# A change to a kernel

A Trainium2 kernel in raw Bass. Each change is traced through the code before it is run; then its result is given, and at the end why.

## The inputs

From the reference program:

~~~python
D_MODEL = 1024
BATCH = 1
SEQ = 256
DEPTH = 1
CHUNK = 64
Q_BLOCK = 128
NORM_EPS = 1e-6
MLA_HEADS = 8
MLA_Q_RANK = 384
MLA_KV_RANK = 256
MLA_NOPE = 64
MLA_ROPE = 32
MLA_QK_DIM = MLA_NOPE + MLA_ROPE
MLA_V = 64
ROPE_THETA = 10000.0
FOX_HEADS = 8
FOX_HEAD_DIM = 64
FOX_WIDTH = FOX_HEADS * FOX_HEAD_DIM
SSM_HEADS = 16
SSM_HEAD_DIM = 64
SSM_INNER = SSM_HEADS * SSM_HEAD_DIM
SSM_GROUPS = 2
SSM_STATE = 128
SSM_CONV = 4
SSM_XBC = SSM_INNER + 2 * SSM_GROUPS * SSM_STATE
D_FF = 2816
FFN_CONV = 3
N_BRANCH = 3
MLA_OUT = MLA_HEADS * MLA_V
MLA_IN = MLA_Q_RANK + MLA_KV_RANK + MLA_ROPE
FOX_IN = 3 * FOX_WIDTH + FOX_HEADS
SSM_IN = SSM_INNER + SSM_XBC + SSM_HEADS
GATE_IN = N_BRANCH * D_MODEL
D_IN = MLA_IN + FOX_IN + SSM_IN + GATE_IN
DEPTH_2 = 2
HEAD_DIM = 64
N_SB_HEADS = 12
SB_WIDTH = N_SB_HEADS * HEAD_DIM
N_MEM_HEADS = 4
MEM_WIDTH = N_MEM_HEADS * HEAD_DIM
MEM_TOKENS = 256
MIX_WIDTH = SB_WIDTH + MEM_WIDTH
POOL_WINDOWS = (2, 4, 8, 16)
SB_BLOCK = 128
def setup_inputs(seed=0):
    out = dict(first_inputs(seed))
    for name, value in second_inputs(seed + 1).items():
        if name != "x":
            out[name + "_2"] = value
    return out
def setup_inputs(seed=0):
    import zlib
    import numpy as np
    out = dict(_drawn_inputs(seed))
    spreads = {}
    factors = {'norm_mix_g': 3.321,
     'b_gate': 8.0,
     'mla_q_norm_g': 8.0,
     'mla_kv_norm_g': 8.0,
     'mla_q_gain': 8.0,
     'mla_k_gain': 8.0,
     'fox_q_gain': 8.0,
     'fox_k_gain': 8.0,
     'ssm_conv_b': 7.439,
     'ssm_D': 45.055,
     'ssm_norm_g': 5.024,
     'norm_ffn_g': 3.937,
     'ffn_conv_b': 8.0,
     'mem_norm_2': 8.0,
     'a_norm_mix_2': 3.907,
     'a_scale_2': 3.93,
     'a_w_mem_kv_2': 2.728,
     'a_norm_ffn_2': 3.438,
     'kv_norm_2': 14.472,
     'b_norm_mix_2': 8.0,
     'b_w_mem_kv_2': 2.925,
     'b_norm_ffn_2': 10.427}
    for name, (base, spread) in spreads.items():
        noise = np.random.default_rng([zlib.crc32(name.encode()), seed]).standard_normal(out[name].shape)
        drawn = base * np.exp(spread * noise) if base else spread * noise
        out[name] = __import__('jax').numpy.asarray(drawn.astype(out[name].dtype))
    for name, factor in factors.items():
        out[name] = (out[name] * factor).astype(out[name].dtype)
    return out
~~~

## The kernel

This version passes the check below. Parts that the changes do not touch are left out, as marked.

~~~python
from collections import Counter
from contextlib import ExitStack
import numpy as np
import concourse.bass as bass
from concourse import mybir
ALU = mybir.AluOpType
ACT = mybir.ActivationFunctionType
AX_X = mybir.AxisListType.X
F32 = mybir.dt.float32
I32 = mybir.dt.int32
F32R = mybir.dt.float32r
P = 128
S = 256
TT = S // P
DM = 1024
KC = DM // P
EPS = 1e-6
NEG = -1e30
MLA_QR, MLA_KVR, NOPE, ROPE = 384, 256, 64, 32
QK = NOPE + ROPE
MLA_IN = MLA_QR + MLA_KVR + ROPE
FOX_W = 512
SSM_IN_W = 1024
SSM_XBC = 1536
N_XBC = SSM_XBC // P
SSM_H = 16
FOX_H = 8
FF = 2816
NFF = FF // P
O_FOX = MLA_IN
O_F = O_FOX + 3 * FOX_W
O_Z = O_F + FOX_H
O_XBC = O_Z + SSM_IN_W
O_DT = O_XBC + SSM_XBC
O_GATE = O_DT + SSM_H
SB_W = 768
# ... lines 37 to 42 stand in the diff
SC_MLA = float(QK) ** -0.5
SC64 = 0.125
def constants():
    at, parts = {}, []
    a = np.arange(P)
    row, col = a[:, None], a[None, :]
    one = np.ones((P, P), np.float32)
    zero = 0 * one
# ... lines 51 to 58 stand in the diff
    put("le_ones", np.concatenate([le, one], 1))
    put("gt_ones_gt", np.concatenate([gt, one, gt], 1))
# ... lines 61 to 72 left out
    inv = (1.0 / (np.float32(10000.0) ** (np.arange(0, ROPE, 2, dtype=np.float32) / np.float32(ROPE))))
    f = np.zeros((P, 1), np.float32)
# ... lines 75 to 83 stand in the diff
    first = np.concatenate(parts, 1)
    put("suffix", np.concatenate([-(row >= col).astype(np.float32), -one], 1))
# ... lines 86 to 92 left out
def parameters(i):
    at, parts = {}, []
    def put(name, m):
        at[name] = sum(x.shape[1] for x in parts)
        parts.append(m)
# ... lines 98 to 113 left out
    rows = np.concatenate([i["fox_b_f"][0], i["ssm_dt_bias"][0]] * 2)
    put("fdt_bias", np.broadcast_to(rows, (P, rows.size)))
    put("A_log", np.broadcast_to(np.tile(i["ssm_A_log"][0], 2), (P, 2 * SSM_H)))
    return at, np.concatenate(parts, 1)
def load_of(w, cols, kp=P):
    m = w[:, cols]
    k = m.shape[0] // kp
    m = m.reshape(k, kp, m.shape[1]).transpose(1, 0, 2).reshape(kp, -1)
    return np.pad(m, ((0, P - kp), (0, 0)))
def cut(w, first, last, step):
    return np.stack([load_of(w, slice(c, c + step)) for c in range(first, last, step)])
# ... lines 125 to 134 stand in the diff
    w["ukv"] = load_of(i["mla_w_ukv"][0], slice(None))[None]
    w["xbc"] = cut(w_in, O_XBC, O_DT, 256)
# ... lines 137 to 164 left out
def load_key(stage, i):
    if stage in ("uk", "uv"):
# ... lines 167 to 169 left out
    if stage == "uq":
        return "uq", i // 2
# ... lines 172 to 178 stand in the diff
        return [(k, name, i) for i in range(4) for k in ("sq", "ns")] + [("nm", name)]
    def late(name, groups):
        per = len(groups) // 4
        out = []
        for i in range(4):
            out += groups[per * i:per * i + per] + [("sq", name, i)]
            if i:
                out.insert(len(out) - 1 - (per > 1), ("ns", name, i - 1))
# ... lines 187 to 203 stand in the diff
        for t in range(n + 2):
# ... lines 205 to 212 left out
    first = [("g", "xbc", n) for n in range(6)] + [("g", "z", n) for n in range(2)]
# ... lines 214 to 217 left out
    rest = [(("g", "gate", n), ("g", "brm", n))[m] for n in range(4) for m in (0, 1)]
# ... lines 219 to 239 left out
    st += late("ffnb", [("g", "outb", n) for n in range(4)]) + [("nm", "ffnb"), ("ffn", "b")]
    st += late("last", down("b")) + [("ns", "last", 3), ("nm", "last")]
# ... lines 242 to 248 stand in the diff
def number(steps):
    group, load, last, s_use, t_use, o_use, normed, split = {}, {}, {}, {}, {}, {}, {}, {}
    g = l = ns = nt = no = nn = 0
    def one(stage, i):
# ... lines 253 to 264 left out
    for s in steps:
# ... lines 266 to 281 left out
        if s[0] == "nm":
            normed[s[1]] = nn
            nn += NORMS[s[1]][3]
# ... lines 285 to 291 stand in the diff
    ends, count = [], 0
# ... lines 293 to 303 left out
def split_before():
    at = {}
    for n, key in BY_SPLIT.items():
        g = LAST[BY_SPLIT[n - 2]] if n >= 2 else -1
        before = BY_LOAD.get(LOAD[key] - RING)
        if before is not None and before not in SPLITS:
            g = max(g, min(LAST[before] + 2, GROUP_OF[key] - 1))
        assert g <= GROUP_OF[key]
        at.setdefault(g, []).append(key)
    return at
GROUP_OF = {}
for _k, _g in GROUP.items():
    for _key in ([(_k[0], 2 * _k[1])] if _k[0][:4] == "down" else []) + [load_key(*_k)]:
# ... lines 317 to 323 stand in the diff
    if behind:
        return late
    return [key for key in SPLIT_AT.get(g, []) if key not in late]
def build(nc, cst_at, par_at, x_in, mem_in, pos_in, cst_in, cst2_in, par_in, w, out):
    with ExitStack() as ctx:
        def sb(name, shape, dt=F32):
            return ctx.enter_context(nc.sbuf_tensor(name, shape, dt))
        def sem(name):
            return ctx.enter_context(nc.semaphore(name))
# ... lines 333 to 335 left out
        cst = sb("cst", [P, cst_in.shape[1]])
        par = sb("par", [P, par_in.shape[1]])
        x = sb("x", [P, KC, S])
        xh = sb("xh", [P, KC, S], F32R)
        xl = sb("xl", [P, KC, S], F32R)
        sqr = sb("sqr", [P, 4 * S])
        lnv = sb("lnv", [P, 2 * S])
        rstd = sb("rstd", [P, 2 * S])
        mk = sb("mk", [P, 2, 2, S])
        mvv = sb("mvv", [P, 2, TT, S])
        fdt = sb("fdt", [P, 4, 48])
# ... lines 347 to 355 left out
        st = sb("st", [P, 2, 8])
        acc = sb("acc", [P, 2, 2 * S])
        sg = sb("sg", [P, 2, 2 * S])
        def zone():
            z = ExitStack()
            return z, lambda name, shape, dt=F32: z.enter_context(nc.sbuf_tensor(name, shape, dt))
        z, zb = zone()
        merged = zb("merged", [P, KC, S])
        vals = zb("vals", [P, 2, TT, FOX_W])
        fv = vals[:, 0, :, :]
        mv = vals[:, 1, :, :]
        fqk = zb("fqk", [P, 8, S])
        mqk = zb("mqk", [P, 16, S])
        xbc = zb("xbc", [P, N_XBC, S])
        mem = zb("mem", [P, KC, S])
# ... lines 371 to 373 left out
        pos = sg[:, 0, :].bitcast(I32)
        trig = merged[:, 0:4, :].rearrange("p (a c) t -> p a (c t)", a=2)
        tg = merged[:, 4:8, :].rearrange("p (a c) t -> p a (c t)", a=2)
        cqkv = xbc[:, 0:5, :]
# ... lines 378 to 380 left out
        xtok = fqk[:, :, :].rearrange("p (t c) s -> p t (c s)", t=2)
        yssm = mqk[:, 0:8, :]
# ... lines 383 to 388 stand in the diff
        z.close()
        z, zb = zone()
# ... lines 391 to 393 left out
        z, zb = zone()
# ... lines 395 to 403 left out
        z, zb = zone()
        pooled = zb("pooled", [P, 8, S])
        mixa = zb("mixa", [P, 8, S])
# ... lines 407 to 410 left out
        banks = [ctx.enter_context(nc.psum_tensor(f"bank{b}", [P, 512], F32)) for b in range(RING)]
# ... lines 412 to 414 left out
        const_in = sem("const_in")
        x_here = [sem(f"x_here{i}") for i in range(4)]
        mem_here, pos_here = sem("mem_here"), sem("pos_here")
        landed = [sem(f"landed{b}") for b in range(RING)]
        grouped = sem("grouped")
        evacuated = [sem(f"evacuated{b}") for b in range(RING)]
# ... lines 421 to 423 left out
        squared, rstd_ready, normed = sem("squared"), sem("rstd_ready"), sem("normed")
# ... lines 425 to 428 left out
        angles, trig_ready = sem("angles"), sem("trig_ready")
# ... lines 430 to 432 left out
        roped = sem("roped")
        decay_ready = sem("decay_ready")
        masked, exped, probs = sem("masked"), sem("exped"), sem("probs")
        headed = sem("headed")
        lin, tanhed, finished = sem("lin"), sem("tanhed"), sem("finished")
        merged_s = sem("merged_s")
        merged_hi, merged_lo = sem("merged_hi"), sem("merged_lo")
        pooled_s = sem("pooled_s")
        up_lin, up_silu, up_hid = sem("up_lin"), sem("up_silu"), sem("up_hid")
# ... lines 442 to 447 stand in the diff
        cst2_here = sem("cst2_here")
        tapped = sem("tapped")
        stored = sem("stored")
        padded = sem("padded")
        def C(name, a=0, b=None):
            o, n = cst_at[name]
            which = cst
            if o >= cst.shape[1]:
                which, o = cst2, o - cst.shape[1]
            return which[:, o + a:o + (n if b is None else b)]
        def Cp(name, p0, p1, a=0, b=None):
            o, n = cst_at[name]
            return cst[p0:p1, o + a:o + (n if b is None else b)]
        def Pm(name, c=0, p0=0, p1=P):
            o = par_at[name] + c
            return par[p0:p1, o:o + 1]
# ... lines 464 to 466 left out
        def flat(ap):
            return ap.rearrange("p a b -> p (a b)")
# ... lines 469 to 487 left out
        def head_io(k, h):
# ... lines 489 to 500 left out
            to = mixm[:, c, :] if k == "mema" else mix_sb[:, 6 + c, :]
            return (qma_ if k == "mema" else qm)[hp:hp + 64, c, :], mk[hp:hp + 64, layer, c, :], mvv[:, layer, :, vs], to
# ... lines 503 to 508 stand in the diff
        def sums_bank(name):
            return Tb if name == "ssm" else Sb[S_USE["nm", name] % 2]
# ... lines 511 to 516 left out
            return (t[:, bass.ds(j, 1), :].rearrange("p o t -> p (o t)") for t in (hid_hi, hid_lo))
# ... lines 518 to 526 stand in the diff
            done = set()
            def load(key):
                n = LOAD[key]
                src = w["ukv" if key[0] == "ukv" else key[0]][key[1]]
                if n >= RING:
                    before = BY_LOAD[n - RING]
                    sp.wait_ge(*((lo_ready, SPLITS[before] + 1) if before in SPLITS else used(before)))
                sp.dma_start(ring[:, n % RING, 0:src.shape[-1]], src).then_inc(landed[n % RING], 16)
            def ffn_loads(name):
# ... lines 536 to 539 left out
                with sp.Fori(1, NFF // RING) as it:
                    for u in range(RING):
                        sp.wait_ge(lo_ready, it * RING + (q0 + u - RING + 1))
                        sp.dma_start(ring[:, (n0 + u) % RING, :],
                                     src[bass.ds(it * RING + u, 1), :, :].rearrange("o p n -> (o p) n"))\
                          .then_inc(landed[(n0 + u) % RING], 16)
# ... lines 546 to 552 stand in the diff
                    for k in ([(s[1], 2 * s[2])] if s[1][:4] == "down" else []) + [key]:
# ... lines 554 to 556 left out
                elif s[0] == "ffn":
                    ffn_loads(s[1])
                    if s[1] == "1":
                        sp.wait_ge(normed, NORMED["ffn1"] + 4)
                        sp.dma_start(cst2[:, :], cst2_in).then_inc(cst2_here, 16)
# ... lines 562 to 566 left out
        def _(pe):
# ... lines 568 to 578 left out
            def have(stage, i):
                g = GROUP[stage, i]
                pe.wait_ge(evacuated[g % RING], g // RING + 1)
# ... lines 582 to 585 left out
            def split_parts(key):
                pe.wait_ge(lo_ready, SPLITS[key] + 1)
                q = SPLITS[key] % 2
                return w_hi[:, q, :], w_lo[:, q, :]
            def three(out, w_of, x_of, ks, wait=None, stationary=True, whole=True):
                for k in ks:
                    if wait is not None:
                        pe.wait_ge(*wait(k))
                    for a, b in ((0, 0), (0, 1), (1, 0)):
                        lhs, rhs = w_of(a, k), x_of(b, k)
                        if not stationary:
                            lhs, rhs = rhs, lhs
                        last = mm(out, lhs, rhs, start=(k == 0 and (a, b) == (0, 0)),
                                  stop=(whole and k == ks[-1] and (a, b) == (1, 0)))
                return last
            def feature3(stage, i, wide, parts, first=None, xs=None):
                xs = xs or (xh, xl)
                W = split_parts(load_key(stage, i))
                b = banks[GROUP[stage, i] % RING]
                for m, (c0, width) in enumerate(parts):
                    last = three(b[0:width, m * S:m * S + S],
                                 lambda a, k: W[a][:, k * wide + c0:k * wide + c0 + width],
                                 lambda a, k: xs[a][:, k, :], range(KC), first if m == 0 else None)
                return last
# ... lines 610 to 634 left out
            def after(norm):
# ... lines 636 to 641 stand in the diff
            def group(stage, i):
                g = GROUP[stage, i]
# ... lines 644 to 646 left out
                    pe.wait_ge(landed[u % RING], 16 * (u // RING + 1))
# ... lines 648 to 659 stand in the diff
                    base = FFN_BASE[stage[4]]
                    hidden = lambda k: (up_hid, base + k + 1)
                    for half in range(2):
                        parts = split_parts((stage, 2 * i + half))
# ... lines 664 to 754 left out
            def total_sums(s):
                _, name, i = s
                if i != 3:
                    return
                if name != "ssm":
                    s_bank(("nm", name))
                n["totals"] += 1
                if name == "last":
                    pe.wait_ge(sq_added, 3 * n["totals"] - 1)
                    b = sums_bank(name)[:, 0:S]
                    for c in range(2):
                        mm(b, C("ones"), total[:, c * S:(c + 1) * S], start=(c == 0), stop=False)
                    pe.wait_ge(sq_part, 4 * n["totals"])
                    for c in range(2):
                        last = mm(b, C("ones"), sqr[:, (2 + c) * S:(3 + c) * S], start=False, stop=(c == 1))
                    last.then_inc(s_done, 1)
                    return
                pe.wait_ge(sq_added, 3 * n["totals"])
                product(sums_bank(name)[:, 0:S], [(C("ones"), total[:, c * S:(c + 1) * S]) for c in range(2)])\
                    .then_inc(s_done, 1)
# ... lines 775 to 885 left out
            for s in STEPS:
# ... lines 887 to 906 left out
                elif s[0] == "xt":
                    b = t_bank(s)
                    pe.wait_ge(finished, 6)
                    for j in range(4):
                        last = nc.tensor.transpose(b[:, j * P:(j + 1) * P],
                                                   xbc[:, 2 * s[1] + j // 2, (j % 2) * P:(j % 2 + 1) * P], C("ident"))
# ... lines 913 to 919 stand in the diff
                    last.then_inc(t_done, 1)
                elif s[0] == "rt":
                    b = t_bank(s)
                    pe.wait_ge(rstd_ready, NORM_AT["mixb"] + 1)
# ... lines 924 to 933 left out
        def _(act):
# ... lines 935 to 938 left out
            def own(ins):
                n["seq"] += 1
                ins.then_inc(act_seq, 1)
                act.wait_ge(act_seq, n["seq"])
            def got(stage, i):
                g = GROUP[stage, i]
                act.wait_ge(grouped, g + 1)
                return banks[g % RING], evacuated[g % RING]
            def high(raw, q, wait_landed, wait_used=None):
                act.wait_ge(*wait_landed)
                if wait_used is not None:
# ... lines 950 to 958 stand in the diff
                if (stage, i) == ("brs", 3):
                    merged_high(2)
                    merged_high(3)
                if stage != "xbc":
# ... lines 963 to 976 stand in the diff
                            last = A(v_sb[:, tt, i * S:(i + 1) * S], b[:, tt * S:(tt + 1) * S], ACT.Identity,
                                     bias=C("zero"), scale=rT[:, tt:tt + 1])
                        last.then_inc(free, 1)
                        return
                    if stage in ("fv", "uv"):
# ... lines 982 to 989 stand in the diff
                elif stage in ("xbc", "z", "gate"):
                    b, free = got(stage, i)
# ... lines 992 to 1011 left out
                    elif stage == "z":
                        A(sg[:, r, :], b[:, :], ACT.Tanh, bias=C("zero"), scale=0.5)
                        A(flat(zs[:, 2 * i:2 * i + 2, :]), b[:, :], ACT.Identity, bias=C("zero"), scale=0.5)\
                            .then_inc(free, 1)
                    else:
                        for m in range(2):
                            c = 2 * i + m
                            to = sg[:, r, m * S:(m + 1) * S] if i < 8 else gates3[:, c - 16, :]
                            last = A(to, b[:, m * S:(m + 1) * S], ACT.Tanh, bias=halves[:, c:c + 1], scale=0.5)
                        last.then_inc(free, 1)
# ... lines 1022 to 1027 stand in the diff
                    return [(summed, 2 * i + 2)]
                if name == "cq":
# ... lines 1030 to 1047 left out
            def squares(name, i=None):
                ch, p, _, _ = NORMS[name]
                src, _, _ = norm_io(name)
                if i == 0 and name in ("ssm", "mixa", "mixb", "last"):
# ... lines 1052 to 1058 stand in the diff
                        last.then_inc(xh_ready, 1)
                if name in SMALL:
                    m = SMALL.index(name)
                    if m == 0:
                        act.wait_ge(normed, n["normed"])
                    elif m >= 2:
                        act.wait_ge(s_done, S_USE["nm", SMALL[m - 2]] + 1)
                    A(sqr[0:p, m % 2 * 2 * S:(m % 2 + 1) * 2 * S].rearrange("p (c t) -> p c t", c=ch), src[:, :, :],
                      ACT.Square, bias=Cp("zero", 0, p)).then_inc(squared, 1)
# ... lines 1068 to 1085 left out
                if i == 3:
                    n["wide"] += 1
                    for g, norm in LAST_PAIR.items():
                        if norm == name:
# ... lines 1090 to 1097 stand in the diff
                if NORM_AT[name]:
                    act.wait_ge(rstd_ready, NORM_AT[name])
                cols = 2 * S if name in SMALL else S
                A(lnv[0:p, 0:cols], sums_bank(name)[0:p, 0:cols], ACT.Ln, bias=Cp("eps", 0, p),
                  scale=1.0 / width).then_inc(s_free[u % 2], 1)
                if n["normed"]:
# ... lines 1104 to 1116 stand in the diff
                u = S_USE["A", k, h]
                b = Sb[u % 2]
                if k == "ssd":
# ... lines 1120 to 1123 left out
                    A(pr[:, r, 0:384], b[:, 0:384], ACT.Exp, bias=C("zero")).then_inc(s_free[u % 2], 1)
# ... lines 1125 to 1206 left out
            act.wait_ge(const_in, 32)
            A(expA[:, :], par[:, par_at["A_log"]:par_at["A_log"] + 2 * SSM_H], ACT.Exp, bias=C("zero"))\
                .then_inc(small_ready, 1)
# ... lines 1210 to 1217 stand in the diff
                elif s[0] == "ffn":
# ... lines 1219 to 1248 left out
        def _(dve):
            n = Counter()
            V = nc.vector
            stt = V.scalar_tensor_tensor
            def own(ins):
                n["seq"] += 1
                ins.then_inc(dve_seq, 1)
                dve.wait_ge(dve_seq, n["seq"])
            def got(stage, i):
                g = GROUP[stage, i]
                dve.wait_ge(grouped, g + 1)
                return banks[g % RING], evacuated[g % RING]
            def copied(stage, i):
                g = GROUP[stage, i]
                dve.wait_ge(evacuated[g % RING], g // RING + 1)
            def low(raw, q, it, count):
                for m, (a, e) in enumerate(halves_of(raw.shape[-1])):
# ... lines 1266 to 1280 stand in the diff
                dve.wait_ge(t_free, use)
                yf_ = y.rearrange("p (t c) -> p t c", t=2)[:, :, 0:FOX_H]
                own(V.tensor_scalar(yf_, yf_, -1.0, None, ALU.mult))
                stt(e, y, -1.0, y, ALU.mult, ALU.max).then_inc(f_y, 1)
                dve.wait_ge(f_e, 1)
                V.tensor_scalar(u, e, 1.0, None, ALU.add).then_inc(f_u, 1)
# ... lines 1287 to 1291 left out
                V.tensor_scalar(logf[:, :, 0:FOX_H], y3[:, :, 0:FOX_H], -1.0, None, ALU.mult)
# ... lines 1293 to 1304 stand in the diff
                    float((np.array([turn - t1], np.float32).view(np.uint32) & np.uint32(0xFFFFF000))
# ... lines 1306 to 1324 stand in the diff
                                flat(merged_h[:, 2 * i:2 * i + 2, :]), ALU.subtract).then_inc(merged_lo, 1)
            def factor(wide, p=P):
                return rstd[0:p, 0:S].unsqueeze(1).to_broadcast([p, 2, wide])
            def group(stage, i):
                if stage != "xbc" and (stage, i) != ("brs", 3):
# ... lines 1330 to 1335 stand in the diff
                    V.tensor_copy(mqk[0:p, c:c + 2, :], b[0:p, :].rearrange("p (a t) -> p a t", a=2)).then_inc(free, 1)
                    return
                if stage in ("qma", "qmb", "kk", "qq", "pool"):
                    b, free = got(stage, i)
# ... lines 1340 to 1342 left out
                    to = padu[0:POOL_C, 0, :, 16:16 + S] if whole is None else whole[:, c:c + 2, :]
                    if stage == "pool":
                        if i == 0:
                            dve.wait_ge(padded, 1)
                        else:
# ... lines 1348 to 1357 stand in the diff
                    dve.wait_ge(lin, i + 1)
# ... lines 1359 to 1378 left out
                elif stage in ("brm", "brf", "brs"):
# ... lines 1380 to 1395 left out
                    if stage != "brf":
                        ins = V.tensor_tensor(pair(merged, i), pair(merged, i), prod[:, :], ALU.add)
# ... lines 1398 to 1429 left out
                elif stage == "wg":
                    b, free = got(stage, i)
# ... lines 1432 to 1435 left out
                    last.then_inc(free, 1)
            def low_parts(name, i):
                if name not in LATE:
# ... lines 1439 to 1445 stand in the diff
                    last.then_inc(normed, 1)
                if i == 3:
                    for g, norm in LAST_PAIR.items():
                        if norm == name:
                            splits(g, behind=True)
            def add_squares(name, i):
# ... lines 1452 to 1460 left out
                V.tensor_tensor(total[:, :], sqr[:, 0:2 * S] if i == 1 else total[:, :],
# ... lines 1462 to 1469 stand in the diff
                ch, p, _, ops = NORMS[name]
                if ops == 1:
                    stt(flat(src), flat(src), Pm(gain, 0, 0, p), rstd[0:p, :], ALU.mult, ALU.mult)\
                        .then_inc(normed, 1)
# ... lines 1474 to 1476 left out
                if name == "last":
                    for i in range(4):
                        dve.wait_ge(gained, i + 1)
# ... lines 1480 to 1504 stand in the diff
                u = S_USE["A", k, h]
# ... lines 1506 to 1610 left out
            dve.wait_ge(const_in, 32)
# ... lines 1612 to 1615 left out
            for s in STEPS:
# ... lines 1617 to 1629 stand in the diff
                elif s[0] == "nm":
                    norm_apply(s)
                elif s[0] == "rope":
# ... lines 1633 to 1636 left out
                    rows = slice(NOPE, QK)
# ... lines 1638 to 1657 left out
        def _(pool):
            n = Counter()
            Q = nc.gpsimd
            def decays(s):
                _, k, h = s
# ... lines 1663 to 1669 stand in the diff
                    pool.wait_ge(s_done, S_USE["A", k, h - 2] + 1 if h >= 2 else S_USE["A", "fox", FOX_H - 2 + h] + 1)
# ... lines 1671 to 1675 left out
            def up(j, u, it):
# ... lines 1677 to 1700 left out
    cst_at, cst, cst2 = constants()
# ... lines 1702 to 1714 left out
    got = r.results[0]["out_0"]
    return got.reshape(P, KC, S).transpose(2, 1, 0).reshape(1, S, DM)
~~~

## The check

Each version is built for the chip and then run in the instruction-level simulator with its race detector on. The run must end, and the outputs must be finite and agree with the reference within bounds. A version can fail by a data race, a semaphore race, a deadlock, NaN or inf, wrong values, a read of memory that it has not written, or a refusal by the build. The simulator fills memory that was never written with NaN and refuses most reads of bytes that still belong to an earlier tile.

## Change 1, to the kernel above

~~~diff
--- before.py
+++ after.py
@@ -37,6 +37,7 @@
 POOL_C = 96
 WINDOWS = (2, 4, 8, 16)
 RING = 4
+EARLY = P + 3
 SLOT = KC * 2 * P
 HALF = NFF // 2
 UQ_W = 8 * QK
@@ -51,8 +52,11 @@
     def put(name, m):
         at[name] = (sum(x.shape[1] for x in parts), m.shape[1])
         parts.append(np.asarray(m, np.float32))
+    put("ones", one)
+    put("eps", np.full((P, 1), EPS))
+    put("one", np.ones((P, 1)))
+    put("zero", np.zeros((P, 1)))
     put("ident", row == col)
-    put("ones", one)
     put("blk", (row // 64) == (col // 64))
     le = (row <= col).astype(np.float32)
     gt = (row > col).astype(np.float32)
@@ -75,9 +79,6 @@
     f[NOPE:NOPE + h, 0] = inv
     f[NOPE + h:NOPE + ROPE, 0] = inv
     put("inv", f)
-    put("eps", np.full((P, 1), EPS))
-    put("one", np.ones((P, 1)))
-    put("zero", np.zeros((P, 1)))
     t = np.arange(16)
     for w in WINDOWS:
         put(f"cnt{w}", np.broadcast_to(1.0 / np.minimum(t + 1, w).astype(np.float32), (P, 16)))
@@ -125,10 +126,9 @@
 def weights(i):
     w_in = i["w_in"][0]
     w = {}
-    w["fdt"] = load_of(np.concatenate([w_in[:, O_F:O_Z], w_in[:, O_DT:O_GATE]], 1), slice(0, 24))[None]
     w["min"] = cut(w_in, 0, 512, 256)
-    w["min2"] = load_of(np.concatenate([w_in[:, 512:640], np.zeros((DM, NOPE), w_in.dtype),
-                                        w_in[:, 640:MLA_IN]], 1), slice(None))[None]
+    w["min2"] = load_of(np.concatenate([w_in[:, 512:640], w_in[:, O_F:O_Z], w_in[:, O_DT:O_GATE],
+                                        np.zeros((DM, NOPE - 24), w_in.dtype), w_in[:, 640:MLA_IN]], 1), slice(None))[None]
     w["fqk"] = cut(w_in, O_FOX, O_FOX + 2 * FOX_W, 256)
     w["fv"] = cut(w_in, O_FOX + 2 * FOX_W, O_F, 256)
     w["uq"] = cut(i["mla_w_uq"][0], 0, UQ_W, UQ_W // 2)
@@ -172,7 +172,7 @@
     if stage[:4] == "down":
         return stage, 2 * i + 1
     return stage, i
-SPLIT = ("fdt", "min", "min2", "fqk", "fv", "xbc", "z", "gate", "brs", "out1", "qma", "pool",
+SPLIT = ("min", "min2", "fqk", "fv", "xbc", "z", "gate", "brs", "out1", "qma", "pool",
          "kk", "kv", "qq", "qmb")
 def order():
     def norm(name):
@@ -187,17 +187,23 @@
         return out
     def down(n):
         return [("g", f"down{n}", c) for c in range(KC)]
-    st = norm("x1") + [("g", "fdt", 0)]
-    st += [("g", "min", 0), ("ft",)] + norm("mem") + [("g", "min", 1), ("g", "min2", 0)]
-    st += [("g", "memkv", 0), ("trig",)] + [("g", "memkv", n) for n in range(1, 4)]
-    st += [("sq", "cq"), ("g", "fqk", 0), ("nm", "cq"), ("sq", "ckv"), ("g", "fqk", 1), ("nm", "ckv")]
-    st += [("sq", "f0"), ("g", "fqk", 2), ("nm", "f0"), ("sq", "f1"), ("g", "fqk", 3), ("nm", "f1")]
-    st += [("sq", "f2"), ("g", "fv", 0), ("nm", "f2"), ("sq", "f3"), ("g", "fv", 1), ("nm", "f3")]
-    up = [("g", "uq", n) for n in range(4)] + [("g", "uk", n) for n in range(4)]
-    up += [("g", "uv", 0), ("g", "uv", 1)]
-    for t, g in enumerate(up):
-        st += [g] + ([("sq", f"m{t}")] if t < 8 else []) + ([("nm", f"m{t - 1}")] if 1 <= t <= 8 else [])
-        st += [("rope", t - 2)] if t >= 2 else []
+    st = [("raw", i) for i in range(4)] + [("first", 0)] + [("sq", "x1", i) for i in range(4)]
+    st += [("first", 1), ("ns", "x1", 0), ("nm", "x1"), ("again", 0), ("again", 1), ("g", "min", 0)]
+    st += [("again", 2), ("again", 3), ("g", "min", 1), ("g", "min2", 0), ("ft",)]
+    st += [("sq", "cq"), ("g", "fqk", 0), ("nm", "cq"), ("trig", 0), ("sq", "ckv"), ("g", "fqk", 1), ("nm", "ckv")]
+    st += [("trig", 1)] + [("sq", "mem", i) for i in range(4)] + [("g", "fqk", 2), ("trig", 2)]
+    st += [("ns", "mem", 0), ("ns", "mem", 3), ("nm", "mem")]
+    dense = [("fqk", 3), ("fv", 0), ("fv", 1), ("memkv", 0), ("memkv", 1), ("memkv", 2)]
+    for t in range(4):
+        st += [("sq", f"f{t}"), ("g", "uq", t), ("nm", f"f{t}"), ("sq", f"m{t}")]
+        st += [("rope", t - 1)] if t else [("trig", 3)]
+        st += [("g", *dense[t]), ("nm", f"m{t}")] + ([] if t else [("sin",)])
+    for t in range(4):
+        st += [("g", "uk", t), ("sq", f"m{4 + t}"), ("rope", 3 + t)]
+        st += [("g", *dense[4 + t])] if t < 2 else [("g", "uv", 0), ("g", "uv", 1)] if t == 3 else []
+        st += [("g", "memkv", 3)] if t == 3 else []
+        st += [("nm", f"m{4 + t}")]
+    st += [("rope", 7)]
     def ticks(heads, fill):
         n = len(heads)
         out = [("G", *heads[0])]
@@ -242,7 +248,7 @@
     return st
 STEPS = order()
 WIDE = {"x1": 4, "mem": 8, "ssm": 4, "ffn1": 4, "mixa": 4, "ffna": 4, "mixb": 8, "ffnb": 4, "last": 4}
-LATE = ("ssm", "ffn1", "mixa", "ffna", "mixb", "ffnb")
+LATE = ("x1", "ssm", "ffn1", "mixa", "ffna", "mixb", "ffnb")
 NORMS = {k: (8, P, DM, n) for k, n in WIDE.items()}
 NORMS |= {"cq": (3, P, MLA_QR, 3), "ckv": (2, P, MLA_KVR, 2)}
 NORMS |= {f"f{n}": (2, P, 64, 1) for n in range(4)} | {f"m{n}": (2, QK, QK, 1) for n in range(8)}
@@ -285,7 +291,7 @@
     return group, load, last, s_use, t_use, o_use, normed, split
 NORM_AT = {s[1]: n for n, s in enumerate(s for s in STEPS if s[0] == "nm")}
 FFN_BASE = {"1": 0, "a": NFF, "b": 2 * NFF}
-SMALL = [f"f{n}" for n in range(4)] + [f"m{n}" for n in range(8)]
+SMALL = [s[1] for s in STEPS if s[0] == "nm" and s[1][1:].isdigit() and s[1] != "x1"]
 SOFTMAX = ("fox", "mla", "mema", "memb")
 GROUP, LOAD, LAST, S_USE, T_USE, O_USE, NORMED, SPLITS = number(STEPS)
 def tanh_uses(steps):
@@ -317,7 +323,7 @@
         GROUP_OF.setdefault(_key, _g)
 SPLIT_AT = split_before()
 LAST_PAIR = {max(GROUP[t[1:]] for t in STEPS[n - 2:n] if t[0] == "g"): s[1] for n, s in enumerate(STEPS)
-             if s[0] == "sq" and s[1] in LATE and s[1] != "ssm" and s[2] == 3}
+             if s[0] == "sq" and s[1] in LATE and s[1] not in ("ssm", "x1") and s[2] == 3}
 def split_at(g, behind=None):
     late = [key for key in SPLIT_AT.get(g, []) if LAST[BY_SPLIT[SPLITS[key] - 2]] == g
             and BY_SPLIT[SPLITS[key] - 2] not in HALVES] if g in LAST_PAIR else []
@@ -383,6 +389,11 @@
         gates3 = mqk[:, 8:16, :]
         z.close()
         z, zb = zone()
+        zb("hole0", [P, 3 * KC, S])
+        xrh = zb("xrh", [P, KC, S], F32R)
+        xrl = zb("xrl", [P, KC, S], F32R)
+        z.close()
+        z, zb = zone()
         zb("hole1", [P, KC, S])
         merged_h = zb("merged_h", [P, KC, S], F32R)
         merged_l = zb("merged_l", [P, KC, S], F32R)
@@ -442,6 +453,8 @@
         hi_ready, lo_ready = sem("hi_ready"), sem("lo_ready")
         half_done = sem("half_done")
         gained = sem("gained")
+        again_t, again_hi, again_lo = sem("again_t"), sem("again_hi"), sem("again_lo")
+        rest_in = sem("rest_in")
         sq_part, sq_added = sem("sq_part"), sem("sq_added")
         t_ready, xh_ready = sem("t_ready"), sem("xh_ready")
         hid_t, hid_high = sem("hid_t"), sem("hid_high")
@@ -503,6 +516,8 @@
         def split_to(name):
             if name == "mixb":
                 return [("kv_norm_2", xn2h, xn2l), ("b_norm_mix_2", xh, xl)]
+            if name == "x1":
+                return [("norm_mix_g", xrh, xrl)]
             return [(norm_io(name)[2], xh, xl)]
         def used(key):
             return (half_done, HALVES[key] + 1) if key in HALVES else (grouped, LAST[key] + 1)
@@ -518,9 +533,8 @@
         block = ctx.enter_context(nc.Block())
         @block.sync
         def _(sp):
-            sp.dma_start(pos[NOPE:QK, :], pos_in).then_inc(pos_here, 16)
+            sp.dma_start(cst[:, 0:EARLY], cst_in[:, 0:EARLY]).then_inc(const_in, 16)
             sp.dma_start(par[:, :], par_in).then_inc(const_in, 16)
-            sp.dma_start(cst[:, :], cst_in).then_inc(const_in, 16)
             for i in range(4):
                 sp.dma_start(flat(x[:, 2 * i:2 * i + 2, :]), x_in[:, i * 2 * S:(i + 1) * 2 * S])\
                   .then_inc(x_here[i], 16)
@@ -546,7 +560,10 @@
                 for j in range(NFF // RING * RING, NFF):
                     load((stage, j))
             for s in STEPS:
-                if s == ("sq", "mem", 0):
+                if s == ("ft",):
+                    sp.dma_start(cst[:, EARLY:], cst_in[:, EARLY:]).then_inc(rest_in, 16)
+                    sp.dma_start(pos[NOPE:QK, :], pos_in).then_inc(pos_here, 16)
+                elif s == ("sq", "cq"):
                     sp.dma_start(flat(mem[:, :, :]), mem_in).then_inc(mem_here, 16)
                 elif s[0] == "g":
                     key = load_key(*s[1:])
@@ -636,6 +653,8 @@
                 if norm == "mixb":
                     return lambda k: (normed, NORMED[norm] + k // 2 * 2 + 1)
                 by = 1 if norm in ("mem", "cq", "ckv") else 2
+                if norm == "again":
+                    return lambda k: (again_lo, k // 2 + 1)
                 return lambda k: (normed, NORMED[norm] + k // by + 1)
             two = [(0, P, 0), (P, P, 0)]
             two3 = [(0, P), (P, P)]
@@ -648,12 +667,21 @@
                 if g >= RING:
                     pe.wait_ge(evacuated[g % RING], g // RING)
                 W = ring[:, u % RING, :]
-                if stage == "fdt":
-                    last = feature3(stage, i, 24, [(0, 24)], after("x1"))
-                elif stage in ("min", "fqk", "xbc", "z", "gate"):
-                    last = feature3(stage, i, 256, two3)
+                raw = (xrh, xrl)
+                if (stage, i) == ("min", 0):
+                    parts = split_parts((stage, i))
+                    for m in range(2):
+                        last = three(banks[g % RING][:, m * S:m * S + S],
+                                     lambda a, k: parts[a][:, k * 256 + m * P:k * 256 + (m + 1) * P],
+                                     lambda a, k: raw[a][:, k, :], range(KC), after("x1") if m == 0 else None)
+                        if m == 0:
+                            total_sums(("ns", "x1", 3))
+                elif stage == "min":
+                    last = feature3(stage, i, 256, two3, None, raw)
+                elif stage in ( "fqk", "xbc", "z", "gate"):
+                    last = feature3(stage, i, 256, two3, after("again") if (stage, i) == ("fqk", 0) else None)
                 elif stage == "min2":
-                    last = feature3(stage, i, P + QK, [(0, P), (P, QK)])
+                    last = feature3(stage, i, P + QK, [(0, P), (P, QK)], None, raw)
                 elif stage == "fv":
                     last = token3(stage, i, 256)
                 elif stage[:4] == "down":
@@ -913,7 +941,8 @@
                     last.then_inc(t_done, 1)
                 elif s[0] == "ft":
                     b = t_bank(s)
-                    have("fdt", 0)
+                    have("min2", 0)
+                    pe.wait_ge(rest_in, 16)
                     for tt in range(TT):
                         last = nc.tensor.transpose(b[:, tt * 24:(tt + 1) * 24], acc[0:24, 0, tt * P:(tt + 1) * P],
                                                    Cp("ident", 0, 24, 0, 24))
@@ -950,9 +979,11 @@
                     act.wait_ge(*wait_used)
                 for a, e in halves_of(raw.shape[-1]):
                     A(w_hi[:, q % 2, a:e], raw[:, a:e], ACT.Copy).then_inc(hi_ready, 1)
-            def splits(g, behind=None):
+            def splits(g, behind=None, only=None):
                 for key in split_at(g, behind):
                     u, q = LOAD[key], SPLITS[key]
+                    if only not in (None, q):
+                        continue
                     high(ring[:, u % RING, 0:w[key[0]].shape[-1]], q, (landed[u % RING], 16 * (u // RING + 1)),
                          used(BY_SPLIT[q - 2]) if q >= 2 else None)
             def group(stage, i):
@@ -963,14 +994,14 @@
                     splits(GROUP[stage, i])
                 if stage == "brs" and 1 <= i <= 2:
                     merged_high(i - 1)
-                copies = {"min", "min2", "fqk", "fv", "uv", "memkv", "kv"}
+                copies = {"min2", "fqk", "fv", "uv", "memkv", "kv"}
                 if stage in copies:
                     b, free = got(stage, i)
                     pair = b[:, :].rearrange("p (a t) -> p a t", a=2)
                     if stage == "min2":
-                        kr = b[NOPE:QK, S:2 * S].unsqueeze(1).to_broadcast([ROPE, 8, S])
-                        A(cqkv[:, 4, :], b[:, 0:S], ACT.Copy)
-                        A(mqk[NOPE:QK, 8:16, :], kr, ACT.Copy).then_inc(free, 1)
+                        act.wait_ge(free, GROUP[stage, i] // RING + 1)
+                        kr = mqk[NOPE:QK, 8, :].unsqueeze(1).to_broadcast([ROPE, 7, S])
+                        own(A(mqk[NOPE:QK, 9:16, :], kr, ACT.Copy))
                         return
                     if stage == "kv":
                         for tt in range(TT):
@@ -982,8 +1013,6 @@
                         to = {"fv": fv, "uv": mv}[stage][:, :, i * S:(i + 1) * S]
                     elif stage == "memkv":
                         to = mk[:, i // 2, :, :] if i % 2 == 0 else mvv[:, i // 2, :, :]
-                    elif stage == "min":
-                        to = cqkv[:, 2 * i:2 * i + 2, :]
                     elif stage == "fqk":
                         to = fqk[:, 2 * i:2 * i + 2, :]
                     A(to, pair, ACT.Copy).then_inc(free, 1)
@@ -1022,6 +1051,8 @@
             def input_ready(name, i):
                 if name == "x1":
                     return [(x_here[i], 16)]
+                if name == "mem" and i == 0:
+                    return [(mem_here, 16), (again_lo, 4)]
                 if name == "mem":
                     return [(mem_here, 16)]
                 if name == "ssm":
@@ -1052,7 +1083,7 @@
                     exp_and_ln()
                 for wait in input_ready(name, i):
                     act.wait_ge(*wait)
-                if name in LATE:
+                if name in LATE and name != "x1":
                     for gain, hi, _ in split_to(name):
                         for c in (2 * i, 2 * i + 1):
                             last = A(hi[:, c, :], src[:, c, :], ACT.Identity, bias=C("zero"), scale=Pm(gain, c))
@@ -1090,8 +1121,6 @@
                             splits(g, behind=True)
             def norm_rstd(s):
                 name = s[1]
-                if name == "x1":
-                    splits(-1)
                 ch, p, width, _ = NORMS[name]
                 u = S_USE[s]
                 act.wait_ge(s_done, u + 1)
@@ -1104,13 +1133,20 @@
                     act.wait_ge(normed, n["normed"])
                 n["normed"] += NORMS[name][3]
                 act.wait_ge(s_free[u % 2], u // 2 + 1)
+                if name == "cq":
+                    act.wait_ge(again_t, 4)
+                    act.wait_ge(evacuated[GROUP["min2", 0] % RING], GROUP["min2", 0] // RING + 1)
                 A(rstd[0:p, 0:cols], lnv[0:p, 0:cols], ACT.Exp, bias=Cp("zero", 0, p), scale=-0.5)\
                     .then_inc(rstd_ready, 1)
-                if name == "x1":
-                    for i in range(4):
-                        act.wait_ge(t_ready, i + 1)
-                        A(flat(xh[:, 2 * i:2 * i + 2, :]), sqr[:, i % 2 * 2 * S:(i % 2 + 1) * 2 * S], ACT.Copy)\
-                            .then_inc(xh_ready, 1)
+            def raw_high(i):
+                act.wait_ge(x_here[i], 16)
+                for c in (2 * i, 2 * i + 1):
+                    last = A(xrh[:, c, :], x[:, c, :], ACT.Identity, bias=C("zero"), scale=Pm("norm_mix_g", c))
+                last.then_inc(xh_ready, 1)
+            def again_high(i):
+                act.wait_ge(again_t, i + 1)
+                A(flat(xh[:, 2 * i:2 * i + 2, :]), sqr[:, i % 2 * 2 * S:(i % 2 + 1) * 2 * S], ACT.Copy)\
+                    .then_inc(again_hi, 1)
             def head_exp(s):
                 _, k, h = s
                 r = h % 2
@@ -1210,8 +1246,14 @@
             for s in STEPS:
                 if s[0] == "g":
                     group(*s[1:])
-                elif s[0] == "trig":
-                    act.wait_ge(angles, 1)
+                elif s[0] == "raw":
+                    raw_high(s[1])
+                elif s[0] == "first":
+                    splits(-1, only=s[1])
+                elif s[0] == "again":
+                    again_high(s[1])
+                elif s[0] == "sin":
+                    act.wait_ge(angles, 2)
                     A(flat(trig[NOPE:QK, :, :]), flat(tg[NOPE:QK, :, :]), ACT.Sin, bias=Cp("zero", NOPE, QK))\
                         .then_inc(trig_ready, 1)
                     exp_and_ln()
@@ -1266,15 +1308,18 @@
                     dve.wait_ge(hi_ready, it * 2 * RING + (2 * count - 1 + m))
                     last = V.tensor_tensor(w_lo[:, q % 2, a:e], raw[:, a:e], w_hi[:, q % 2, a:e], ALU.subtract)
                 last.then_inc(lo_ready, 1)
-            def splits(g, behind=None):
+            def splits(g, behind=None, only=None):
                 for key in split_at(g, behind):
                     u, q = LOAD[key], SPLITS[key]
+                    if only not in (None, q):
+                        continue
                     low(ring[:, u % RING, 0:w[key[0]].shape[-1]], q, 0, q + 1)
             def pair(ap, i):
                 return flat(ap[:, 2 * i:2 * i + 2, :])
             def softplus():
                 use = T_USE["ft",] + 1
                 dve.wait_ge(t_done, use)
+                dve.wait_ge(rest_in, 16)
                 y, e, u, l = (fdt[:, j, :] for j in range(4))
                 o = par_at["fdt_bias"]
                 V.tensor_tensor(y, Tb[:, 0:48], par[:, o:o + 48], ALU.add).then_inc(t_free, 1)
@@ -1293,12 +1338,9 @@
                 dve.wait_ge(small_ready, 1)
                 stt(adt[:, :, :], y3[:, :, FOX_H:24], -1.0, expA[:, :].rearrange("p (t h) -> p t h", t=2),
                     ALU.mult, ALU.mult).then_inc(f_ready, 1)
-            def angles_():
-                dve.wait_ge(pos_here, 16)
+            def angles_(piece):
                 rows = slice(NOPE, QK)
                 a, k = acc[rows, 0, :], acc[rows, 1, :]
-                own(V.tensor_copy(a, pos[rows, :]))
-                own(V.tensor_scalar(a, a, Cp("inv", NOPE, QK), None, ALU.mult))
                 turn = 2.0 * np.pi
                 t1 = float(np.float32(6.28125))
                 t2 = float(np.float32(turn - t1).view(np.uint32) & np.uint32(0xFFFFF000)) and \
@@ -1306,19 +1348,23 @@
                           .view(np.float32)[0])
                 t3 = float(np.float32(turn - t1 - t2))
                 magic = 1.5 * 2.0 ** 23
-                for j, (quarter, shift) in enumerate(((0.0, 0.0), (0.25, np.pi / 2))):
-                    to = tg[rows, j, :]
+                j = piece // 2
+                quarter, shift = ((0.0, 0.0), (0.25, np.pi / 2))[j]
+                to = tg[rows, j, :]
+                if piece == 0:
+                    dve.wait_ge(pos_here, 16)
+                    own(V.tensor_copy(a, pos[rows, :]))
+                    own(V.tensor_scalar(a, a, Cp("inv", NOPE, QK), None, ALU.mult))
+                if piece % 2 == 0:
                     own(V.tensor_scalar(k, a, 1.0 / turn, quarter, ALU.mult, ALU.add))
                     own(V.tensor_scalar(k, k, magic, None, ALU.add))
                     own(V.tensor_scalar(k, k, magic, None, ALU.subtract))
                     own(stt(to, k, -t1, a, ALU.mult, ALU.add))
-                    own(stt(to, k, -t2, to, ALU.mult, ALU.add))
-                    own(stt(to, k, -t3, to, ALU.mult, ALU.add))
-                    own(V.tensor_scalar(to, to, float(shift), 3.1415925, ALU.add, ALU.min))
-                    last = V.tensor_scalar(to, to, -3.1415925, None, ALU.max)
-                    if j == 0:
-                        own(last)
-                last.then_inc(angles, 1)
+                    return
+                own(stt(to, k, -t2, to, ALU.mult, ALU.add))
+                own(stt(to, k, -t3, to, ALU.mult, ALU.add))
+                own(V.tensor_scalar(to, to, float(shift), 3.1415925, ALU.add, ALU.min))
+                V.tensor_scalar(to, to, -3.1415925, None, ALU.max).then_inc(angles, 1)
             def merged_low(i):
                 dve.wait_ge(merged_hi, i + 1)
                 V.tensor_tensor(flat(merged_l[:, 2 * i:2 * i + 2, :]), pair(merged, i),
@@ -1330,6 +1376,16 @@
                     splits(GROUP[stage, i])
                 if (stage, i) in (("qma", 0), ("kk", 0), ("brs", 0)):
                     dve.wait_ge(rstd_ready, n["norms"] + 1)
+                if stage in ("min", "min2"):
+                    b, free = got(stage, i)
+                    if stage == "min":
+                        V.tensor_tensor(cqkv[:, 2 * i:2 * i + 2, :], b[:, :].rearrange("p (a t) -> p a t", a=2),
+                                        factor(S), ALU.mult).then_inc(free, 1)
+                        return
+                    V.tensor_tensor(acc[0:24, 0, 0:S], b[0:24, S:2 * S], rstd[0:24, 0:S], ALU.mult)
+                    V.tensor_tensor(mqk[NOPE:QK, 8, :], b[NOPE:QK, S:2 * S], rstd[NOPE:QK, 0:S], ALU.mult)
+                    V.tensor_tensor(cqkv[:, 4, :], b[:, 0:S], rstd[:, 0:S], ALU.mult).then_inc(free, 1)
+                    return
                 if stage in ("uq", "uk"):
                     b, free = got(stage, i)
                     p, c = (QK, 2 * i) if stage == "uq" else (NOPE, 8 + 2 * i)
@@ -1348,10 +1404,7 @@
                             dve.wait_ge(pooled_s, i)
                     V.tensor_tensor(to, b[0:p, :].rearrange("p (a t) -> p a t", a=2),
                                     factor(S, p), ALU.mult).then_inc(free, 1)
-                if stage == "fdt":
-                    b, free = got("fdt", 0)
-                    V.tensor_copy(acc[0:24, 0, 0:S], b[0:24, 0:S]).then_inc(free, 1)
-                elif stage == "xbc":
+                if stage == "xbc":
                     b, free = got(stage, i)
                     r = n["fin"] % 2
                     n["fin"] += 1
@@ -1439,7 +1492,7 @@
                     return
                 for gain, hi, lo in split_to(name):
                     n["xl"] += 1
-                    dve.wait_ge(xh_ready, 4 + n["xl"])
+                    dve.wait_ge(xh_ready, n["xl"])
                     for c in (2 * i, 2 * i + 1):
                         last = stt(lo[:, c, :], norm_io(name)[0][:, c, :], Pm(gain, c), hi[:, c, :],
                                    ALU.mult, ALU.subtract)
@@ -1462,8 +1515,6 @@
                                 sqr[:, 0:2 * S] if i == 2 else sqr[:, 2 * S:4 * S], ALU.add).then_inc(sq_added, 1)
             def norm_apply(s):
                 name = s[1]
-                if name == "x1":
-                    splits(-1)
                 n["norms"] += 1
                 dve.wait_ge(rstd_ready, n["norms"])
                 src, to, gain = norm_io(name)
@@ -1480,25 +1531,24 @@
                         V.tensor_tensor(x[:, 2 * i:2 * i + 2, :], x[:, 2 * i:2 * i + 2, :], factor(S), ALU.mult)\
                             .then_inc(normed, 1)
                     return
-                if name == "x1":
-                    def rest(i):
-                        dve.wait_ge(xh_ready, i + 1)
-                        V.tensor_tensor(pair(xl, i), sqr[:, i % 2 * 2 * S:(i % 2 + 1) * 2 * S], pair(xh, i),
-                                        ALU.subtract).then_inc(normed, 1)
-                    for i in range(4):
-                        if i >= 2:
-                            dve.wait_ge(normed, NORMED[name] + i - 1)
-                        for c in (2 * i, 2 * i + 1):
-                            o = (i % 2 * 2 + c % 2) * S
-                            last = stt(sqr[:, o:o + S], x[:, c, :], Pm(gain, c), rstd[:, 0:S], ALU.mult, ALU.mult)
-                        last.then_inc(t_ready, 1)
-                        if i:
-                            rest(i - 1)
-                    rest(3)
-                    return
                 for c in range(ch):
                     stt(to[:, c, :], src[:, c, :], Pm(gain, c), rstd[:, 0:S], ALU.mult, ALU.mult)\
                         .then_inc(normed, 1)
+            def again(i):
+                def rest(i):
+                    dve.wait_ge(again_hi, i + 1)
+                    V.tensor_tensor(pair(xl, i), sqr[:, i % 2 * 2 * S:(i % 2 + 1) * 2 * S], pair(xh, i),
+                                    ALU.subtract).then_inc(again_lo, 1)
+                if i >= 2:
+                    dve.wait_ge(again_lo, i - 1)
+                for c in (2 * i, 2 * i + 1):
+                    o = (i % 2 * 2 + c % 2) * S
+                    last = stt(sqr[:, o:o + S], x[:, c, :], Pm("norm_mix_g", c), rstd[:, 0:S], ALU.mult, ALU.mult)
+                last.then_inc(again_t, 1)
+                if i:
+                    rest(i - 1)
+                if i == 3:
+                    rest(3)
             def head_probs(s):
                 _, k, h = s
                 r = h % 2
@@ -1617,13 +1667,20 @@
                 if s[0] == "g":
                     group(*s[1:])
                 elif s[0] == "trig":
-                    angles_()
+                    angles_(s[1])
                 elif s[0] == "ft":
                     softplus()
                 elif s[0] == "ffn":
                     ffn(s[1])
+                elif s[0] == "raw":
+                    low_parts("x1", s[1])
+                elif s[0] == "first":
+                    splits(-1, only=s[1])
+                elif s[0] == "again":
+                    again(s[1])
                 elif s[0] == "sq" and len(s) == 3:
-                    low_parts(*s[1:])
+                    if s[1] != "x1":
+                        low_parts(*s[1:])
                     add_squares(*s[1:])
                     if s[1:] == ("mixa", 3):
                         V.memset(padu[:, :, :, 0:16], 0.0).then_inc(padded, 1)
@@ -1663,7 +1720,7 @@
                 if k not in ("fox", "ssd"):
                     return
                 if n["G"] == 0:
-                    pool.wait_ge(const_in, 32)
+                    pool.wait_ge(rest_in, 16)
                     pool.wait_ge(f_ready, 1)
                 n["G"] += 1
                 if h >= 2 or k == "ssd":
~~~

### Trace

**1. The diff, hunk by hunk.**
- `EARLY = P + 3`; `ones, eps, one, zero` move to the front of `cst`.
- `fdt` weights fold into `min2`; `fdt` leaves `SPLIT`.
- `order()` is rewritten: raw/first/again steps, four `trig` pieces, `sin`, and `uq`/`uk` interleaved with `fqk 3`, `fv` and `memkv`.
- `x1` joins `LATE`; `SMALL` follows step order; `LAST_PAIR` excludes `x1`.
- A zone puts `xrh`, `xrl` behind `hole0`; new semaphores are `again_t`, `again_hi`, `again_lo`, `rest_in`.
- SP splits the `cst` load and moves the `pos` and `mem` loads.
- PE: `min`/`min2` read the raw parts, the x1 sum sits inside `min 0`, `fqk 0` waits `again_lo`, and `ft` waits `min2` and `rest_in`.
- ACT: `only=` filter, `min` copies dropped, `kr` copied from `mqk`, raw and again high parts, extra rstd waits.
- DVE: scaled evacuation of `min`/`min2`, `angles_` in pieces, `again`, and `xh_ready` without the offset 4.
- Pool waits `rest_in`.

**2. Constants.** The four early entries take 128+1+1+1 = 131 columns = `EARLY`. `const_in` still gets 16+16 = 32. `ident` is read after `pe.wait_ge(rest_in, 16)`. `inv` is read by DVE after the same wait in `softplus`, whose `ft` precedes `("trig", 0)`. Closed.

**3. min2 columns.** 128 + 8 + 16 + 40 + 32 = 224 = P + QK. The second half has fdt in rows 0..23 and kr in rows 64..95, matching `b[0:24, S:2*S]` and `b[NOPE:QK, S:2*S]`. Each DVE operand there starts at partition 0 or 64, consistently. Each instruction has one PSUM input.

**4. Aliasing of xrh/xrl.** `hole0` is 24*S words: merged 8, vals 8, fqk 8. So `xrh` is mqk chunks 0..7 and `xrl` is 8..15. DVE writes `mqk[NOPE:QK, 8, :]` only after `got("min2")`, when PE has finished its last raw read. ACT writes chunks 9..15 after `act.wait_ge(free, ...)`. Safe.

**5. Can sqr be overwritten while `rest(3)` reads it?** DVE order is again 2, again 3, min 1, min2. ACT waits for the `min2` evacuation before it reaches `("sq", "cq")`. That evacuation follows `rest(3)` in DVE's strict FIFO, and its own increment comes later. The same wait covers cqkv, now DVE-written. For rstd, `cq` waits `again_t` 4 and the `min2` evacuation.

**6. Counts.** `xh_ready` gets 4 from `raw_high`; `low_parts` waits 1..4, then 5 onward for ssm. `normed` gets 4 for x1. Angles pieces 1 and 3 give 2, which `sin` awaits. These agree.

**7. First pairs.** `split_at(-1)` holds q = 0 and 1 (`min 0`, `min 1`). `only=0` and `only=1` each do one. PE's `min 0` does its first half, then the x1 sums, so rstd and the DVE evacuation can follow. No cycle at the start.

**8. Group and load numbers under the new order.** Groups: min0 0, min1 1, min2 2, fqk0..2 3..5, uq0 6, fqk3 7, uq1 8, fv0 9, uq2 10, fv1 11, uq3 12, memkv0 13, uk0 14, memkv1 15, uk1 16, memkv2 17, uk2 18, uk3 19, uv0 20, uv1 21, memkv3 22, then presumably xbc0 23, xbc1 24.
Loads in first-use order: min0 0, min1 1, min2 2, fqk0..2 3..5, (uq,0) 6, fqk3 7, fv0 8, (uq,1) 9, fv1 10, memkv0 11, ukv 12, memkv1 13, memkv2 14, memkv3 15, xbc0 16, xbc1 17. The mapping of uk/uv to one key and the numbering body are partly left out. `w["ukv"]` is a single block, though, and a memkv group of 256 columns fills the 2048-word slot, so each memkv has its own load.

**9. Where do the xbc splits fall?** Split numbers: min0 0, min1 1, min2 2, fqk0..3 3..6, fv0 7, fv1 8, xbc0 9, xbc1 10.
- xbc0: `g = LAST[fv0]` = 9. The key at `LOAD[key] - RING` = 12 is ukv, unsplit, LAST 21. So `max(9, min(23, 22))` = 22.
- xbc1: `g = LAST[fv1]` = 11. Load 13 is memkv1, unsplit, LAST 15. So `max(11, min(17, 23))` = 17.

xbc1 is therefore scheduled at group 17, before xbc0 at 22. The assertion `g <= GROUP_OF[key]` holds for both, so nothing rejects this. In the old order, xbc0's slot came from fv1 (a split key) and ukv's slot went to xbc3, so no such inversion arose there.

**10. Run ACT at memkv2 (group 17).** `if stage != "xbc": splits(GROUP[stage, i])` calls `high` for xbc1 before evacuating memkv2. It waits for `landed[17 % 4 = 1]` ≥ 16*5 = 80, meaning loads 1, 5, 9, 13 and 17 have landed.
SP issues in order. Before load 17 it must pass load 16, which waits `used(ukv)`: `grouped` ≥ 22.
PE must then finish group 21. `group` waits `evacuated[21 % 4 = 1]` ≥ 21 // 4 = 5, counting groups 1, 5, 9, 13 and 17. The fifth is ACT's evacuation of memkv2, behind ACT's own wait. The cycle ACT → SP → PE → ACT is closed.

**11. Does DVE hang independently?** At group 17 it runs `low(..., q, 0, q + 1)` with q = 10, so count 11; m = 0 waits `hi_ready` ≥ 21. Splits 0..8 give 18 increments and xbc1 would give at most 20. So DVE also stalls there, and the w_hi order assumption is broken.

**12. Could an unseen line undo it?** If the fill after the norms did not open with xbc groups, the keys would change. But `first = [("g", "xbc", n) ...]` lists xbc then z, all split keys, so the first two split keys would meet the same ring slots 12 and 13.

**13. Remaining places.** The rope body and cq's `input_ready` are left out. The printed order keeps every rope after its norm, with `sin` ahead of rope 0. Nothing there fails earlier.

**14. Weighing.** Aliasing, constants and counts close. The split schedule puts xbc1 ahead of xbc0 and makes ACT wait on a load that needs its own evacuation. This does not depend on timing. The forecast is a deadlock around memkv2, with residual doubt from the omitted numbering lines.

Verdict before the run: it deadlocks (chance of passing: 13 in 100).

### Result

The version deadlocked.

~~~text
DeadlockException: Deadlock detected!
simulate(): machine quiescent with 25 timeline(s) still parked — deadlock:
  core 0 I-1153: parked on SemWait { wait: SyncWait { sync_type: semaphore, id: 125, ant_name: Some("normed"), wait_mode: sem_ge_imm, wait_value: Some(27), wait_reg: None }, receive_overhead_ns: 29 }
  core 0 I-11580: parked on SemWait { wait: SyncWait { sync_type: semaphore, id: 116, ant_name: Some("s_done"), wait_mode: sem_ge_imm, wait_value: Some(25), wait_reg: None }, receive_overhead_ns: 35 }
[cut]
~~~

## Trying a fix

Steps 9 and 10 found it: xbc1 is split at 17, xbc0 at 22. `normed` 27 is `m5`'s only increment, due in DVE after memkv2; its waiter is likely PE at rope 5. `s_done` 25 is likely Pool's. The message is cut. `split_before` must keep places in split order.

~~~diff
--- before.py
+++ after.py
@@ -309,7 +309,7 @@
 HALVES = {k: n for n, k in enumerate(k for k in LOAD if k[0][:4] == "down" and k[1] % 2 == 0)}
 def split_before():
-    at = {}
+    at, g = {}, -1
     for n, key in BY_SPLIT.items():
-        g = LAST[BY_SPLIT[n - 2]] if n >= 2 else -1
+        g = max(g, LAST[BY_SPLIT[n - 2]] if n >= 2 else -1)
         before = BY_LOAD.get(LOAD[key] - RING)
         if before is not None and before not in SPLITS:
~~~

Both xbc0 and xbc1 now split at group 22, in that order. Load 16 needs only group 21, which needs memkv2's evacuation, and that no longer waits for a split. The counts of `hi_ready` then match again. Earlier places were already in order. The run never reached the heads under the shifted group, load and split numbers, so a second fault there is the main risk. Chance of passing: 71 in 100.

The patched version passed the check.

The run confirms that the stop was the order of the split places; the patched version was not run on a chip. It does not confirm the waiters that the try calls likely, which rest on left-out lines. The patch cures the fault: of the places traced here only `xbc1` moves, from 17 to 22. The five groups of lead that this takes away could never be used, because load 17 stands behind load 16 in SP's queue, and load 16 waits for group 21. Another place for a fix is `order()`, by bringing the last use of `ukv` forward (not run).

## Why change 1 failed

The rule is in the code: split order must follow SP's load order and the `hi_ready` counts. `split_before()` computed each key's place alone, and its assert compares it only with the key's own group. Before the change nothing but the order of the steps kept the places from decreasing. The Trainium skill's page on debugging hangs names unsatisfiable semaphore waits as a cause of hangs, so a chip would hang too (not run).

The trace in hindsight. The forecast of a deadlock was right, by the real cause. Step 9 decided it; steps 10 and 11 followed it to the waits, and their numbers recount correctly.

One slip: step 12's "ring slots 12 and 13" are loads 12 and 13, in slots 0 and 1.

Step 10 names group 21's `evacuated` wait. That wait exists, but the message suggests that PE stopped earlier, likely at rope 5 after uk2.

Steps 8 and 12 rested on left-out lines of `number()` and `order()`. The hang, and the pass of the patched version, which only keeps the places from decreasing, support their numbering. No second fault showed.

To carry over. When steps are reordered in a kernel whose prefetch or split positions are computed from that order, recompute the position of each key and check that positions never decrease in split order, because the in-order load queue and the running semaphore counts assume it.
